# A change to a kernel

A Trainium2 kernel in raw Bass. Each change is traced through the code before it is run; then its result is given, and at the end why.

## The inputs

From the reference program:

~~~python
D_MODEL = 1024
BATCH = 1
SEQ = 256
DEPTH = 2
D_MIX = D_MODEL
HG_HEADS = 4
HG_WIDTH = D_MIX // 4
HG_HEAD_DIM = HG_WIDTH // HG_HEADS
HG_KEY_DIM = 64
HG_CHUNK = 16
LRU_WIDTH = D_MIX // 4
LRU_BLOCKS = 4
LRU_BLOCK_DIM = LRU_WIDTH // LRU_BLOCKS
CONV_WIDTH = 4
LRU_C = 8.0
DA_WIDTH = D_MIX - HG_WIDTH - LRU_WIDTH
DA_HEADS = 4
DA_HEAD_DIM = DA_WIDTH // (2 * DA_HEADS)
Q_BLOCK = 128
D_FF = 3584
N_EXPERTS = 8
TOP_K = 2
N_DENSE = (DEPTH + 1) // 2
N_MOE = DEPTH // 2
DN_ALPHA = (2.0 * DEPTH) ** 0.25
DN_BETA = (8.0 * DEPTH) ** -0.25
EPS = 1e-5
PROJ_SIZES = (HG_HEADS * HG_KEY_DIM, HG_HEADS * HG_KEY_DIM, HG_WIDTH, HG_WIDTH,
              LRU_WIDTH, LRU_WIDTH, DA_WIDTH, DA_WIDTH, DA_WIDTH)
PROJ_SPLITS = tuple(sum(PROJ_SIZES[:i + 1]) for i in range(len(PROJ_SIZES) - 1))
D_PROJ = sum(PROJ_SIZES)
kernel_name = 'hybrid_hgrn2_rglru_diffattn_moe_deepnorm'
~~~

The reference program's inputs, by name, type and shape:

~~~text
x: float32 [1, 256, 1024]
w_in: float32 [2, 1024, 3072]
w_out: float32 [2, 1024, 1024]
hg_lb_logits: float32 [2, 256]
hg_norm_g: float32 [2, 256]
lru_conv_w: float32 [2, 4, 256]
lru_conv_b: float32 [2, 256]
lru_wa: float32 [2, 4, 64, 64]
lru_ba: float32 [2, 256]
lru_wx: float32 [2, 4, 64, 64]
lru_bx: float32 [2, 256]
lru_lambda: float32 [2, 256]
da_lq1: float32 [2, 64]
da_lk1: float32 [2, 64]
da_lq2: float32 [2, 64]
da_lk2: float32 [2, 64]
da_norm_g: float32 [2, 512]
ln1_g: float32 [2, 1024]
ln1_b: float32 [2, 1024]
ln2_g: float32 [2, 1024]
ln2_b: float32 [2, 1024]
ffn_wg: float32 [1, 1024, 3584]
ffn_wu: float32 [1, 1024, 3584]
ffn_wd: float32 [1, 3584, 1024]
router_w: float32 [1, 1024, 8]
moe_wg: float32 [1, 8, 1024, 3584]
moe_wu: float32 [1, 8, 1024, 3584]
moe_wd: float32 [1, 8, 3584, 1024]
~~~

## The kernel

This version passes the check below. Parts that the changes do not touch are left out, as marked.

~~~python
import math
from contextlib import ExitStack
import concourse.bass as bass
from concourse import mybir
P = 128
SLOT_RAW = 3
SLOT_SPLIT = 3
AHEAD = 3
PIECE = 2048
FAR = -3.0e38
def decoder_trunk(nc, x, w_in, w_out, hg_lb_logits, hg_norm_g, lru_conv_w, lru_conv_b, lru_wa, lru_ba,
                  lru_wx, lru_bx, lru_lambda, da_lq1, da_lk1, da_lq2, da_lk2, da_norm_g,
# ... lines 13 to 16 left out
    _, SEQ, D = x.shape
    DEPTH = w_in.shape[0]
    TB = SEQ // P
    DC = D // P
    NCOL = w_in.shape[2] // 256
    F = ffn_wg.shape[2]
    FB = F // 512
    E = moe_wg.shape[1]
    TOP_K = 2
    HALF = P // 2
# ... lines 27 to 37 left out
    OUT_ORDER = [1, 0, 2, 3]
    N_MIX = NCOL + len(OUT_ORDER)
    N_FFN = 6 * FB
    MIX0 = [l * (N_MIX + N_FFN) for l in range(DEPTH)]
    DENSE0 = MIX0[0] + N_MIX
# ... lines 43 to 48 left out
    TURN = N_FFN // FB
# ... lines 50 to 52 left out
    with ctx:
        def sb(name, shape, dt=f32, where=ctx):
            return where.enter_context(nc.sbuf_tensor(name, shape, dt))
        def sem(name):
            return ctx.enter_context(nc.semaphore(name))
# ... lines 58 to 62 left out
        mixT_hi = sb("mixT_hi", [P, DC * SEQ], f32r)
# ... lines 64 to 66 left out
        mixT_lo = sb("mixT_lo", [P, DC * SEQ], f32r)
        actT_lo = sb("actT_lo", [P, DC * SEQ], f32r)
        raw = ring_t[0:SLOT_RAW]
        norm_gb = sb("norm_gb", [P, 2, D])
# ... lines 71 to 74 left out
        before = sb("before", [P, P], bf16)
# ... lines 76 to 102 left out
        stats = sb("stats", [P, TB, 2, 6])
        mean_var = sb("mean_var", [P, TB, 2])
        std = sb("std", [P, TB])
        rstd = sb("rstd", [P, TB])
# ... lines 107 to 152 left out
        hid_sig = sb("hid_sig", [P, 1024])
        hid = sb("hid0", [P, 1024])
        hid1 = sb("hid1", [P, 512])
        hid2 = [hid[:, 0:512], hid1[:, :]]
# ... lines 157 to 195 left out
        def last_bank(t, h):
            return bank[3 if t + h == 0 else 4 + 2 * t + h]
        bank = [ctx.enter_context(nc.psum_tensor(f"bank{k}", [P, 512], f32)) for k in range(8)]
        full = [sem(f"full{k}") for k in range(SLOT_RAW)]
        got = [sem(f"got{k}") for k in range(RING)]
        got_once = [sem(f"got_once{k}") for k in range(ONCE)]
        hi_ready, lo_ready, used = sem("hi_ready"), sem("lo_ready"), sem("used")
        x_in = [sem(f"x_in{t}") for t in range(TB)]
        vec_in, gate_in, lam_in, norm_in, rw_in, stored = [
# ... lines 205 to 212 stand in the diff
        xc_ready, gates_done, act_lru, tanh_done, root_in, root_done, gelu_in, gelu_sig, lru_out, lru_hi = [
            sem(n) for n in ("xc_ready gates_done act_lru tanh_done root_in root_done gelu_in gelu_sig "
                             "lru_out lru_hi").split()]
        score_done, score_taken, max_done, prob_done, ratio_done, w_done, wT_done, wT_taken = [
            sem(n) for n in "score_done score_taken max_done prob_done ratio_done w_done wT_done wT_taken".split()]
        hpv_done, hsq_done, hms_done, hstd_done, hgate_done, hout_done, hT_done, hT_hi_ready, mix_lo = [
            sem(n) for n in "hpv_done hsq_done hms_done hstd_done hgate_done hout_done hT_done hT_hi_ready mix_lo".split()]
# ... lines 220 to 226 stand in the diff
            sem(n) for n in "routed_done rank_done items_done xs_done xs_free".split()]
        m_pick, m_pickT, m_pick_out, m_slot, m_gath, m_xg_tok, m_xgT, m_xg_hi, m_xg_lo, m_back, m_acc = [
            sem(n) for n in ("m_pick m_pickT m_pick_out m_slot m_gath m_xg_tok m_xgT m_xg_hi m_xg_lo "
                             "m_back m_acc").split()]
        m_silu, m_h, m_T, m_T_hi, m_T_lo, m_y_full, m_y_half = [
            sem(n) for n in "m_silu m_h m_T m_T_hi m_T_lo m_y_full m_y_half".split()]
        dve_step, act_step, pool_step = sem("dve_step"), sem("act_step"), sem("pool_step")
        def ring(c, turns=0):
            return c % SLOT_RAW, c % SLOT_SPLIT, 16 * (c // SLOT_RAW + 1) + 16 * (TURN // SLOT_RAW) * turns, c + TURN * turns
        actT = [t[:, :].rearrange("p (c t) -> p c t", c=DC) for t in (actT_hi, actT_lo)]
        xg_hi, xg_lo = actT_lo[:, 0:DC * P], actT_lo[:, DC * P:2 * DC * P]
        hT_hi, hT_lo = mixT_lo[:, 0:8 * P], mixT_lo[:, 8 * P:16 * P]
# ... lines 239 to 243 left out
        parts = part_t + w_lo + [actT_hi, mixT_hi]
# ... lines 245 to 253 left out
        def early(c, i):
# ... lines 255 to 265 left out
        mixT = [t[:, :].rearrange("p (c t) -> p c t", c=DC) for t in (mixT_hi, mixT_lo)]
        x_whole_t = ring_t[SLOT_RAW + AHEAD + SLOT_SPLIT][:, :].rearrange("p (c t) -> p c t", c=DC)
        def x_whole_part(q):
            return x_whole_t[:, 4 * (q % 2):4 * (q % 2) + 4, q // 2 * P:(q // 2 + 1) * P]
# ... lines 270 to 285 left out
        def _(sp):
# ... lines 287 to 315 left out
            def load_piece(c, i, src, flat=False, first=False):
# ... lines 317 to 319 left out
                if not first or k >= 2 * RING + ONCE:
                    sp.wait_ge(used, c + N_FFN * i - RING + 1)
                elif k >= RING + ONCE:
                    sp.wait_ge(used, c - RING - ONCE + 1)
# ... lines 324 to 424 left out
        def _(pool):
# ... lines 426 to 445 left out
            for n in range(2 * DEPTH):
                g, b = ((ln1_g, ln1_b), (ln2_g, ln2_b))[n % 2]
                if n:
                    pool.wait_ge(norm_used, n)
                if n == 2 * DEPTH - 1:
                    pool.wait_ge(xs_free, 1)
                pool.dma_start(norm_gb[:, 0, :], g[n // 2:n // 2 + 1, :].to_broadcast((P, D))).then_inc(norm_in, 16)
                pool.dma_start(norm_gb[:, 1, :], b[n // 2:n // 2 + 1, :].to_broadcast((P, D))).then_inc(norm_in, 16)
# ... lines 454 to 499 left out
        def _(pe):
            def product(o, a, b, first, last):
                pe.matmul(o, a[0], b[0], start=first, stop=False, skip_group_check=True)
                pe.matmul(o, a[1], b[0], start=False, stop=False, skip_group_check=True)
                return pe.matmul(o, a[0], b[1], start=False, stop=last, skip_group_check=True)
            def piece(c, width, turns=0):
                _, k, _, n = ring(c, turns)
                pe.wait_ge(lo_ready, n + 1)
                return [t[:, :].rearrange("p (c n) -> p c n", n=width) for t in (w_hi[k], w_lo[k])]
            def keep_clock(k, times, width=512):
                for _ in range(times):
                    pe.matmul(bank[k][:, 0:width], zeros[:, :], keep[0][:, 0:width] if width > P else zeros[:, :],
                              start=True, stop=True)
            def add_zero(k, times):
                for _ in range(times):
                    pe.matmul(bank[k][:, :], zeros[:, :], keep[0][:, :], start=False, stop=False,
                              skip_group_check=True)
            def add_residual(first, t, h, start=False):
                pe.matmul(bank[first + 2 * t + h][:, :], ident_alpha[:, :], xres[:, t, h * 512:(h + 1) * 512],
                          start=start, stop=False, skip_group_check=True)
            def transpose_x(n):
# ... lines 521 to 531 stand in the diff
                    else:
                        pe.wait_ge(x_ready, 2 * TB * (n - 1) + q + 1)
                    for c in range(4):
                        last = pe.transpose(bank[q][:, c * P:(c + 1) * P],
                                            xres[:, t, (4 * h + c) * P:(4 * h + c + 1) * P], ident[:, :])
# ... lines 537 to 546 stand in the diff
                    for c in range(4):
                        last = pe.transpose(bank[q][:, c * P:(c + 1) * P],
                                            xres[:, q // 2, (4 * (q % 2) + c) * P:(4 * (q % 2) + c + 1) * P], ident[:, :])
                    last.then_inc(xT_done, 1)
                def logits(t, chunks):
                    for c in chunks:
                        last = pe.matmul(bank[5 + t][:, 0:E], x_whole_t[:, c, t * P:(t + 1) * P], rw[:, c, :],
                                         start=c == 0, stop=c == DC - 1, skip_group_check=True)
# ... lines 555 to 561 stand in the diff
                turn(2)
                turn(3)
                keep_clock(7, 2)
                pe.wait_ge(x_whole, 3)
                logits(1, range(4))
                pe.wait_ge(x_whole_end, 1)
                logits(1, range(4, DC)).then_inc(logit_done, 1)
            def project(l, j):
                w = piece(MIX0[l] + j, 256)
# ... lines 571 to 579 stand in the diff
                        else:
                            a = [t[:, c, g * P:(g + 1) * P] for t in w]
                            b = [t[:, c, :] for t in actT]
                        last = product(bank[j % 4][:, g * 256:(g + 1) * 256], a, b, c == 0, c == DC - 1)
                last.then_inc(used, 1)
# ... lines 585 to 621 left out
            def scores(l, r):
                if r == 0:
                    pe.wait_ge(taken, NCOL * l + 9)
# ... lines 625 to 627 left out
                for h in range(2 if r < 2 else DA_HEADS):
                    for m in range(2):
                        rows = slice(64 * m, 64 * m + 64)
                        if r < 2:
                            last = pe.matmul(bank[6 + m][:, h * 256:(h + 1) * 256], dq[rows, 2 * r + h, P:2 * P],
                                             dk[rows, 2 * r + h, :], start=True, stop=True)
                        else:
# ... lines 635 to 667 stand in the diff
                    for u in range(4):
                        head = 2 * (u % 2) + u // 2
# ... lines 670 to 677 left out
                    last = pe.transpose(bank[k][:, h * P:(h + 1) * P], w[:, h, :], ident[:, :])
                last.then_inc(wT_done, 1)
# ... lines 680 to 687 stand in the diff
                    if j == 0 and l == 0:
                        pe.wait_ge(vec_in, 16 * 8)
                        pe.transpose(bank[7][:, 0:N_VEC], vec_rows[:, :], ident[0:N_VEC, 0:N_VEC]).then_inc(vecT_done, 1)
                    if j == 3 and l == 0:
                        pe.wait_ge(consts2, 1)
                        pe.wait_ge(lam_done, 1)
                        pe.matmul(bank[7][:, 0:DEPTH], ones[0:1, :], lam_one[:, :], start=True,
# ... lines 695 to 700 left out
                        scores(l, 2)
                    if j == 4:
# ... lines 703 to 709 stand in the diff
                pe.wait_ge(w_done, 3 * l + 2)
                transpose_weights(6, prob1[:, 0, :, P:2 * P])
                transpose_weights(7, prob1[:, 0, :, 0:P])
                add_residual(0, 0, 0)
# ... lines 714 to 733 left out
                pe.wait_ge(mix_lo, 4 * l + 2)
# ... lines 735 to 739 left out
                                            dout[:, t, h * P:(h + 1) * P], ident[:, :])
                last.then_inc(dT_done, 1)
# ... lines 742 to 775 stand in the diff
            pe.matmul(bank[4][:, E:2 * E], before[:, :], routed[:, 1, :], start=True, stop=False)
            pe.matmul(bank[4][:, E:2 * E], all_ones[:, :], routed[:, 0, :], start=False, stop=True)
# ... lines 778 to 780 left out
            keep_clock(3, 4)
# ... lines 782 to 793 left out
            def up_full(f, p, m, wide=True):
                for q in range(4 if wide else 2):
# ... lines 796 to 801 left out
                    last.then_inc(used, 1)
            def up_half(c0, m, i, wide=True):
                width = 512 if wide else 256
                for q in range(4 if wide else 2):
                    w = whole_piece(c0 + q, 2 * width, i)
                    for k in range(2 if wide else 4):
                        c = 2 * q + k if wide else 4 * q + k
                        for r in range(2):
                            last = pe.matmul(bank[m][HALF * r:HALF * r + HALF, 0:width],
                                             xh[:, c % 4, HALF * (c // 4):HALF * (c // 4) + HALF],
                                             w[:, k, width * r:width * r + width], start=c == 0, stop=c == DC - 1,
                                             skip_group_check=True, tile_position=(0, HALF * r))
                    last.then_inc(used, 1)
# ... lines 815 to 824 left out
            def down_full(f, p, n, pieces=range(4), first=False):
                pe.wait_ge(m_T_lo, n)
                for d in pieces:
# ... lines 828 to 833 left out
                    last.then_inc(used, 1)
            def down_half(c, n, i, wide=True, first=False, pieces=range(4), hTh=hTh):
                pe.wait_ge(m_T_lo, n)
                for d in pieces if wide else range(2):
# ... lines 838 to 846 left out
                    last.then_inc(used, 1)
# ... lines 848 to 863 left out
            def gather_half(n):
                pe.wait_ge(m_pick, n)
                for t in range(TB):
                    for r in range(2):
                        last = pe.matmul(bank[6][HALF * r:HALF * r + HALF, :], pick[:, t, 0:HALF],
                                         xs[:, t, r * 512:(r + 1) * 512], start=t == 0, stop=t == TB - 1,
                                         skip_group_check=True, tile_position=(0, HALF * r))
# ... lines 871 to 937 left out
            def last_half(i, g):
# ... lines 939 to 954 left out
                for t in range(TB):
                    for h in range(2):
                        rows = slice(HALF * h, HALF * h + HALF)
                        pe.matmul(last_bank(t, h)[:, :], pickT[rows, t * P:(t + 1) * P], y_tok[rows, 0:512],
                                  start=False, stop=True, skip_group_check=True).then_inc(m_back, 1)
# ... lines 960 to 1026 left out
        def _(act):
# ... lines 1028 to 1032 left out
            def hi(c, turns=0):
                slot, k, landed, n = ring(c, turns)
                act.wait_ge(full[slot], landed)
# ... lines 1036 to 1046 stand in the diff
            def norm_std(n, t):
                act.wait_ge(var_done, TB * n + t + 1)
                act.activation(std[:, t:t + 1], mean_var[:, t, 1:2], ACT.Sqrt, bias=eps[:, :]).then_inc(ln_std, 1)
# ... lines 1050 to 1059 left out
            def take_weights(l, n):
                act.wait_ge(wT_done, 3 * l + n + 1)
                act.activation(pairT[:, :, (1, 2, 0)[n], :, :],
                               bank[(6, 7, 5)[n]][:, :].rearrange("p (g h t) -> p g h t", g=2, h=2),
                               ACT.Copy).then_inc(wT_taken, 1)
# ... lines 1065 to 1071 stand in the diff
                    hi(MIX0[l] + j + 3)
                    act.wait_ge(used, MIX0[l] + j + 1)
# ... lines 1074 to 1076 left out
                    if kind == HQ:
                        act.activation(hq[:, :], b[:, :], ACT.Copy)
                        done = act.activation(sig[:, :], b[:, :], ACT.Sigmoid)
                    elif kind == HF:
# ... lines 1081 to 1104 left out
                    done.then_inc(taken, 1)
# ... lines 1106 to 1141 left out
                    if j == 8:
                        act.wait_ge(lru_out, l + 1)
                        act.activation(mixT_hi[:, 2 * SEQ:4 * SEQ], lr[:, :], ACT.Copy).then_inc(lru_hi, 1)
# ... lines 1145 to 1173 left out
                for h in range(DA_HEADS):
                    last = act.activation(mixT_hi[:, (4 + h) * SEQ:(5 + h) * SEQ],
                                          bank[4 + h // 2][:, (h % 2) * SEQ:(h % 2 + 1) * SEQ], ACT.Copy,
                                          scale=da_g[:, 4 * l + h:4 * l + h + 1])
                    if h % 2:
                        last.then_inc(dT_hi_ready, 1)
# ... lines 1180 to 1210 stand in the diff
            act.wait_ge(gap_done, 1)
            act.activation(gates[:, 0, :], gates[:, 3, :], ACT.Exp).then_inc(gap_exp, 1)
            def hi_part(f, p, i):
# ... lines 1214 to 1216 left out
                act.wait_ge(used, c + N_FFN * i - back + 1)
                act.activation(w_hi[(split_count(f, p) - 1) % SLOT_SPLIT][:, :], ring_w[slot_of(c)],
                               ACT.Copy).then_inc(hi_ready, 1)
            def silu_full(n, done, wide=True):
                act.wait_ge(used, done)
# ... lines 1222 to 1225 left out
            def silu_half(n, done, wide=True, first=False):
                act.wait_ge(used, done)
# ... lines 1228 to 1230 left out
                act.activation(hid_sig[:, 0:width], bank[0][:, 0:width], ACT.Silu).then_inc(m_silu, 1)
            def turned_full(n, wide=True):
                act.wait_ge(m_T, n)
                for k in range(2 if wide else 1):
                    act.activation(hT_hi[:, k * 512:(k + 1) * 512], bank[6 + k][:, :], ACT.Copy).then_inc(m_T_hi, 1)
# ... lines 1236 to 1240 left out
            def rows_half(n):
                act.wait_ge(m_gath, n)
                act.activation(xg_tok[:, 0:512], bank[6][:, :], ACT.Copy).then_inc(m_xg_tok, 1)
            def pick_out(n):
                act.wait_ge(m_pickT, n)
                act.activation(picked_next[:, :], bank[3][:, 0:SEQ + 1], ACT.Copy).then_inc(m_pick_out, 1)
            def pick_taken(n):
                act.wait_ge(m_pick_out, n)
                act.activation(pickT[:, :], picked_next[:, 0:SEQ], ACT.Copy)
                act.activation(gate_slot[:, :], picked_next[:, SEQ:SEQ + 1], ACT.Copy).then_inc(m_slot, 1)
            def gathered_full(n):
                act.wait_ge(m_xgT, n)
                for k in range(2):
                    act.activation(xg_hi[:, k * 512:(k + 1) * 512], bank[6 + k][:, :],
                                   ACT.Copy).then_inc(m_xg_hi, 1)
            def output_full(n, done):
                act.wait_ge(used, done)
# ... lines 1258 to 1261 left out
            def output_half(n, done):
                act.wait_ge(used, done)
                act.wait_ge(m_slot, n)
                act.activation(y_tok[:, 0:512], bank[4][:, :], ACT.Copy, scale=gate_slot[:, :]).then_inc(m_y_half, 1)
# ... lines 1266 to 1354 left out
            act.wait_ge(used, SEAM0 + 2 + N_FFN * i)
            act.wait_ge(m_slot, i + 1)
            act.activation(y_tok[:, 0:512], bank[4][:, :], ACT.Copy, scale=gate_slot[:, :]).then_inc(m_y_half, 1)
# ... lines 1358 to 1360 left out
        def _(dve):
            count = [0]
            def step(ins):
                count[0] += 1
                ins.then_inc(dve_step, 1)
                dve.wait_ge(dve_step, count[0])
            def lo(c, turns=0):
                slot, k, _, n = ring(c, turns)
                dve.wait_ge(hi_ready, n + 1)
                dve.tensor_tensor(w_lo[k][:, :], raw[slot][:, :], w_hi[k][:, :].bitcast(f32),
                                  ALU.subtract).then_inc(lo_ready, 1)
            def mark(ins):
                count[0] += 1
                ins.then_inc(dve_step, 1)
                return count[0]
            def xT_lo_part(n, q):
                dve.wait_ge(xT_hi_ready, 2 * TB * n + q + 1)
                dve.tensor_tensor(xT_part(1, q), bank[q][:, :].rearrange("p (c t) -> p c t", c=4),
                                  xT_part(0, q).bitcast(f32), ALU.subtract).then_inc(xT_lo_ready, 1)
            def xT_lo(n):
                for q in range(2 * TB):
# ... lines 1382 to 1415 stand in the diff
                h = 1 << (m - 1)
# ... lines 1417 to 1419 left out
                dve.tensor_tensor(o[:, :, 0, :], edge, v[:, :, 0, :], ALU.subtract)
                dve.tensor_tensor(o[:, :, 1, :], v[:, :, 1, :], edge, ALU.subtract).then_inc(rel_done, 1)
# ... lines 1422 to 1523 left out
            for l in range(DEPTH):
                m0 = MIX0[l]
# ... lines 1526 to 1555 left out
                for j in range(4):
                    made = []
                    for c in range(2):
# ... lines 1559 to 1563 left out
                        else:
                            dve.wait_ge(dve_step, conv_step[c])
# ... lines 1566 to 1568 left out
                dve.wait_ge(dve_step, last)
                dve.sem_inc(xc_ready, 1)
                for m in range(1, HG_LEVELS):
                    if m == 1 and l == 0:
                        dve.wait_ge(lamB_done, 1)
                        dve.tensor_scalar(lam_neg[:, :], bank[7][:, 0:DEPTH], -1.0, None, ALU.mult).then_inc(lam_taken, 1)
# ... lines 1575 to 1579 left out
                    if m == 1:
                        dve.wait_ge(taken, NCOL * l + 4)
# ... lines 1582 to 1598 left out
                    if m == 6:
                        dve.wait_ge(dve_step, scanned)
                        dve.tensor_tensor(lr[:, :], lr[:, :], lgate, ALU.mult).then_inc(lru_out, 1)
                    if m == 7:
                        dve.wait_ge(lru_hi, l + 1)
                        s = slice(2 * SEQ, 4 * SEQ)
                        dve.tensor_tensor(mixT_lo[:, s], lr[:, :], mixT_hi[:, s].bitcast(f32),
                                          ALU.subtract).then_inc(mix_lo, 1)
# ... lines 1607 to 1635 left out
                last.then_inc(mix_lo, 1)
# ... lines 1637 to 1644 left out
                lo(m0 + 15)
                for h in range(DA_HEADS):
                    if h % 2 == 0:
                        dve.wait_ge(dT_hi_ready, 2 * l + h // 2 + 1)
                    s = slice((4 + h) * SEQ, (5 + h) * SEQ)
                    last = dve.scalar_tensor_tensor(mixT_lo[:, s], bank[4 + h // 2][:, (h % 2) * SEQ:(h % 2 + 1) * SEQ],
                                                    da_g[:, 4 * l + h:4 * l + h + 1], mixT_hi[:, s].bitcast(f32),
                                                    ALU.mult, ALU.subtract)
                    if h % 2:
# ... lines 1654 to 1681 stand in the diff
                dve.wait_ge(logit_done, t + 1)
                step(dve.tensor_copy(logit[:, t, :], bank[5 + t][:, 0:E]))
                step(dve.max(best[:, t, :], logit[:, t, :]))
                last = mark(dve.max_index(best_at[:, t, :], best[:, t, :], logit[:, t, :]))
            dve.wait_ge(dve_step, last)
            step(dve.tensor_copy(best_f[:, :, :], best_at[:, :, :]))
            for k in range(TOP_K):
                last = mark(dve.tensor_tensor(hot[:, k, :, :], iota_row[:, 0:E].unsqueeze(1).to_broadcast((P, TB, E)),
                                              best_f[:, :, k:k + 1].to_broadcast((P, TB, E)), ALU.is_equal))
            dve.wait_ge(dve_step, last)
            dve.tensor_tensor(routed[:, :, :], hot[:, 0, :, :], hot[:, 1, :, :], ALU.add).then_inc(routed_done, 1)
            dve.tensor_tensor(gates[:, 3, :], best[:, :, 1], best[:, :, 0], ALU.subtract).then_inc(gap_done, 1)
# ... lines 1694 to 1711 left out
            dve.wait_ge(dve_step, last)
# ... lines 1713 to 1715 left out
            dve.wait_ge(dve_step, last)
# ... lines 1717 to 1732 left out
            def order_overflow():
# ... lines 1734 to 1757 left out
                dve.wait_ge(dve_step, a)
# ... lines 1759 to 1764 left out
            def order_slots():
# ... lines 1766 to 1769 left out
                dve.wait_ge(dve_step, b)
# ... lines 1771 to 1774 left out
            def lo_part(f, p):
                slot = slot_of(at(p))
                dve.wait_ge(hi_ready, split_count(f, p))
                dve.tensor_tensor(ring_lo[slot], ring_w[slot], w_hi[(split_count(f, p) - 1) % SLOT_SPLIT][:, :].bitcast(f32),
                                  ALU.subtract).then_inc(lo_ready, 1)
# ... lines 1780 to 1813 left out
            def accumulate(i, full):
                for q in range(2 * TB):
# ... lines 1816 to 1818 left out
                    dve.tensor_tensor(half(t, h), half(t, h), bank[4 + 2 * t + h][:, :], ALU.add).then_inc(m_acc, 1)
# ... lines 1820 to 1897 left out
            full_item(n_first + 3, 1, slice(LIGHT0, LIGHT0 + 1))
            seam_full_half(n_first + 3, 1)
            half_item(n_first + 4, slice(HEAVY0 + 2, HEAVY0 + 3), iota_row[:, :])
            seam_half_full(n_first + 4, 2)
            full_item(n_first + 5, 2, slice(LIGHT0 + 1, LIGHT0 + 2))
# ... lines 1903 to 1905 left out
            half_block(i, 3)
            turned_half(NB * i + 4, False, hTh=hT_last)
# ... lines 1908 to 1916 stand in the diff
        "lru_wx", "lru_bx", "lru_lambda", "da_lq1", "da_lk1", "da_lq2", "da_lk2", "da_norm_g",
        "ln1_g", "ln1_b", "ln2_g", "ln2_b", "ffn_wg", "ffn_wu", "ffn_wd", "router_w", "moe_wg", "moe_wu", "moe_wd"]
def kernel(**inputs):
# ... lines 1920 to 1924 left out
    for name in _INS:
        a = np.ascontiguousarray(inputs[name])
        arrays[f"in_{name}"] = a
        args.append(nc.dram_tensor(f"in_{name}", a.shape, mybir.dt.from_np(a.dtype), kind="ExternalInput").ap())
    args.append(nc.dram_tensor("out_x", inputs["x"].shape, mybir.dt.float32, kind="ExternalOutput").ap())
# ... lines 1930 to 1932 left out
~~~

## The check

Each version is built for the chip and then run in the instruction-level simulator with its race detector on. The run must end, and the outputs must be finite and agree with the reference within bounds. A version can fail by a data race, a semaphore race, a deadlock, NaN or inf, wrong values, a read of memory that it has not written, or a refusal by the build. The simulator fills memory that was never written with NaN and refuses most reads of bytes that still belong to an earlier tile.

## Change 1, to the kernel above

~~~diff
--- before.py
+++ after.py
@@ -205,8 +205,8 @@
             sem(n) for n in "vec_in gate_in lam_in norm_in rw_in stored".split()]
         consts, consts2, lam_taken, vecT_done, vec_done, lam_exp, lam_done, lamB_done, lx_blank = [
             sem(n) for n in "consts consts2 lam_taken vecT_done vec_done lam_exp lam_done lamB_done lx_blank".split()]
-        early_done, x_ready, xT_done, xT_hi_ready, xT_lo_ready, norm_used = [
-            sem(n) for n in "early_done x_ready xT_done xT_hi_ready xT_lo_ready norm_used".split()]
+        sums_done, x_ready, xT_done, xT_hi_ready, xT_lo_ready, norm_used = [
+            sem(n) for n in "sums_done x_ready xT_done xT_hi_ready xT_lo_ready norm_used".split()]
         taken, f_ready, logf_done, qk_ready, rel_done, exp_done, side_done, level_done, level_taken = [
             sem(n) for n in ("taken f_ready logf_done qk_ready rel_done exp_done side_done "
                              "level_done level_taken").split()]
@@ -220,7 +220,7 @@
         dpv_done, dsq_done, dms_done, dstd_done, dout_done, dT_done, dT_hi_ready = [
             sem(n) for n in "dpv_done dsq_done dms_done dstd_done dout_done dT_done dT_hi_ready".split()]
         soft_ready, decay_done, var_done, ln_std = [sem(n) for n in "soft_ready decay_done var_done ln_std".split()]
-        d_silu, d_h, d_hi, d_lo, dense_early = [sem(n) for n in "d_silu d_h d_hi d_lo dense_early".split()]
+        d_silu, d_h, d_hi, d_lo = [sem(n) for n in "d_silu d_h d_hi d_lo".split()]
         x_whole, x_whole_end, logit_done, gap_done, gap_exp, m_gate = [
             sem(n) for n in "x_whole x_whole_end logit_done gap_done gap_exp m_gate".split()]
         routed_done, rank_done, items_done, xs_done, xs_free = [
@@ -521,11 +521,12 @@
                 for q in range(2 * TB):
                     t, h = q // 2, q % 2
                     if n == 2 and q == TB:
-                        keep_clock(3, 18)
+                        keep_clock(3, 7)
                     if n == 1 and q == TB:
                         add_residual(4, 0, 0, True)
                         add_residual(4, 0, 1, True)
-                        keep_clock(7, 4)
+                    if n and q == TB + 1:
+                        keep_clock(3, 5)
                     if n == 0:
                         pe.wait_ge(x_in[t], 16)
                         pe.wait_ge(consts, 1)
@@ -537,10 +538,20 @@
                     last.then_inc(xT_done, 1)
                 if n == 1:
                     add_residual(4, 1, 0, True)
-                    add_residual(4, 1, 1, True)
-                elif n:
-                    keep_clock(7, 5)
-                pe.wait_ge(xT_lo_ready, 2 * TB * (n + 1) - 1)
+                pe.wait_ge(xT_hi_ready, 2 * TB * (n + 1) - 1)
+                pe.wait_ge(xT_lo_ready, 2 * TB * n + 1)
+            def first_products(o, w, x, n):
+                for part in range(2):
+                    for c in range(4 * part, 4 * part + 4):
+                        if c == 4:
+                            pe.wait_ge(xT_hi_ready, 2 * TB * (n + 1))
+                        for k in range(2):
+                            pe.matmul(o, w(k, c), x(0, c), start=c + k == 0, stop=False, skip_group_check=True)
+                for c in range(DC):
+                    if c % 4 == 0:
+                        pe.wait_ge(xT_lo_ready, 2 * TB * (n + 1) - 1 + c // 4)
+                    last = pe.matmul(o, w(0, c), x(1, c), start=False, stop=c == DC - 1, skip_group_check=True)
+                return last
             def route_x():
                 def turn(q):
                     pe.wait_ge(x_ready, 2 * TB * (2 * DEPTH - 2) + q + 1)
@@ -555,7 +566,7 @@
                     return last
                 turn(0)
                 turn(1)
-                keep_clock(7, 6)
+                keep_clock(7, 8)
                 pe.wait_ge(rw_in, 16)
                 pe.wait_ge(x_whole, 2)
                 logits(0, range(DC)).then_inc(logit_done, 1)
@@ -571,9 +582,11 @@
                 if j >= 4:
                     pe.wait_ge(taken, NCOL * l + j - 3)
                 for g in range(2):
+                    if j == 0 and g == 0:
+                        first_products(bank[0][:, 0:256], lambda k, c: w[k][:, c, 0:P], lambda k, c: actT[k][:, c, :],
+                                       2 * l)
+                        continue
                     for c in range(DC):
-                        if j == 0 and g == 0 and c == 4:
-                            pe.wait_ge(xT_lo_ready, 2 * TB * (2 * l + 1))
                         if ORDER[j] in TOKEN_MAJOR:
                             a = [t[:, c, g * P:(g + 1) * P] for t in actT]
                             b = [t[:, c, :] for t in w]
@@ -635,33 +648,37 @@
                             last = pe.matmul(bank[6 + m][:, h * P:(h + 1) * P], dq[rows, h, 0:P],
                                              dk[rows, h, 0:P], start=True, stop=True)
                 last.then_inc(score_done, 1)
+            def out_half(w, j, c, t, h):
+                d = 2 * OUT_ORDER[j] + c
+                return product(bank[2 * t + h][:, :], [m[:, d, t * P:(t + 1) * P] for m in mixT],
+                               [v[:, c, h * 512:(h + 1) * 512] for v in w], j == 0 and c == 0, j == 3 and c == 1)
             def out_part(w, j, c, t):
-                d = 2 * OUT_ORDER[j] + c
                 for h in range(2):
-                    last = product(bank[2 * t + h][:, :], [m[:, d, t * P:(t + 1) * P] for m in mixT],
-                                   [v[:, c, h * 512:(h + 1) * 512] for v in w],
-                                   j == 0 and c == 0, j == 3 and c == 1)
+                    last = out_half(w, j, c, t, h)
                 return last
             def out_project(l, j, between=None):
                 w = piece(MIX0[l] + NCOL + j, D)
                 for c in range(2):
                     for t in range(TB):
+                        if j == 0 and c == 0:
+                            pe.wait_ge(taken, NCOL * l + (10 if t == 0 else NCOL))
                         last = out_part(w, j, c, t)
                     if c == 0 and between is not None:
                         between(l)
                 last.then_inc(used, 1)
             def out_project_attention(l):
                 for t in range(TB):
-                    for j in (2, 3):
-                        if t == 0:
-                            pe.wait_ge(mix_lo, 4 * l + j + 1)
-                        w = piece(MIX0[l] + NCOL + j, D)
-                        for c in range(2):
-                            last = out_part(w, j, c, t)
-                        if t == 1:
-                            last.then_inc(used, 1)
-                    if t == 0:
-                        last.then_inc(early_done, 1)
+                    for h in range(2):
+                        for j in (2, 3):
+                            if t + h == 0:
+                                pe.wait_ge(mix_lo, 4 * l + j + 1)
+                            w = piece(MIX0[l] + NCOL + j, D)
+                            for c in range(2):
+                                last = out_half(w, j, c, t, h)
+                            if t and h:
+                                last.then_inc(used, 1)
+                        if not (t and h):
+                            last.then_inc(sums_done, 1)
             def hgrn_values(l):
                 pe.wait_ge(level_taken, HG_LEVELS * (l + 1))
                 for t in range(TB):
@@ -680,8 +697,6 @@
             pe.wait_ge(consts, 1)
             keep_clock(7, 40, P)
             for l in range(DEPTH):
-                if l:
-                    keep_clock(3, 18)
                 transpose_x(2 * l)
                 for j in range(NCOL):
                     project(l, j)
@@ -703,7 +718,6 @@
                         if l == 0:
                             pe.wait_ge(lam_taken, 1)
                         lru_gates(l)
-                pe.wait_ge(taken, NCOL * (l + 1))
                 pe.wait_ge(mix_lo, 4 * l + 1)
                 out_project(l, 0, hgrn_values)
                 pe.wait_ge(score_taken, 3 * l + 3)
@@ -742,34 +756,54 @@
                 add_residual(0, 1, 1)
                 add_zero(0, 4)
                 out_project_attention(l)
-                keep_clock(7, 8)
                 if l:
                     route_x()
                     continue
                 transpose_x(2 * l + 1)
-                with pe.Fori(0, FB) as fb:
+                add_residual(4, 1, 1, True)
+                def gate_up(fb):
                     for k in range(4):
                         w = piece(DENSE0 + k, 256, fb)
                         for g in range(2):
+                            if k == 0 and g == 0:
+                                first_products(bank[0][:, 0:SEQ], lambda m, c: w[m][:, c, 0:P],
+                                               lambda m, c: actT[m][:, c, :], 1)
+                                continue
                             for c in range(DC):
-                                if k == 0 and g == 0 and c == 4:
-                                    pe.wait_ge(xT_lo_ready, 4 * TB)
                                 last = product(bank[k][:, g * SEQ:(g + 1) * SEQ],
                                                [t[:, c, g * P:(g + 1) * P] for t in w],
                                                [t[:, c, :] for t in actT], c == 0, c == DC - 1)
                         last.then_inc(used, 1)
+                def down_part(w, h, t, n):
+                    for c in range(2):
+                        last = product(bank[4 + 2 * t + n][:, :], [m[:, 2 * h + c, t * P:(t + 1) * P] for m in mixT],
+                                       [v[:, c, n * 512:(n + 1) * 512] for v in w], False, True)
+                    return last
+                with pe.Fori(0, FB - 1) as fb:
+                    gate_up(fb)
                     for h in range(2):
                         w = piece(DENSE0 + 4 + h, D, fb)
                         pe.wait_ge(d_lo, 2 * fb + h + 1)
                         for t in range(TB):
-                            for c in range(2):
-                                for n in range(2):
-                                    last = product(bank[4 + 2 * t + n][:, :],
-                                                   [m[:, 2 * h + c, t * P:(t + 1) * P] for m in mixT],
-                                                   [v[:, c, n * 512:(n + 1) * 512] for v in w], False, True)
-                            if t == 0:
-                                last.then_inc(dense_early, 1)
+                            for n in range(2):
+                                last = down_part(w, h, t, n)
                         last.then_inc(used, 1)
+                gate_up(FB - 1)
+                ws = []
+                for h in range(2):
+                    ws.append(piece(DENSE0 + 4 + h, D, FB - 1))
+                    pe.wait_ge(d_lo, 2 * (FB - 1) + h + 1)
+                    for n in range(2):
+                        last = down_part(ws[h], h, 0, n)
+                        if h:
+                            last.then_inc(sums_done, 1)
+                for n in range(2):
+                    for h in range(2):
+                        last = down_part(ws[h], h, 1, n)
+                        if n:
+                            last.then_inc(used, 1)
+                    if not n:
+                        last.then_inc(sums_done, 1)
             keep_clock(7, 5)
             pe.wait_ge(routed_done, 1)
             pe.matmul(bank[4][:, 0:E], before[:, :], routed[:, 0, :], start=True, stop=True)
@@ -1036,11 +1070,15 @@
                 if c >= SLOT_SPLIT:
                     act.wait_ge(used, n - SLOT_SPLIT + 1)
                 act.activation(w_hi[k][:, :], raw[slot][:, :], ACT.Copy).then_inc(hi_ready, 1)
-            def xT_hi(n):
-                for q in range(2 * TB):
+            def xT_hi(n, parts=range(2 * TB)):
+                for q in parts:
                     act.wait_ge(xT_done, 2 * TB * n + q + 1)
                     act.activation(xT_part(0, q), bank[q][:, :].rearrange("p (c t) -> p c t", c=4),
                                    ACT.Copy).then_inc(xT_hi_ready, 1)
+            def x_whole_copy(q):
+                act.wait_ge(xT_done, 2 * TB * (2 * DEPTH - 1) + q + 1)
+                act.activation(x_whole_part(q), bank[q][:, :].rearrange("p (c t) -> p c t", c=4),
+                               ACT.Copy).then_inc(x_whole, 1)
             def exps(l, m):
                 act.wait_ge(rel_done, 8 * l + m)
                 act.activation(rel[m % 2][:, :], rel[m % 2][:, :], ACT.Exp).then_inc(exp_done, 1)
@@ -1065,7 +1103,7 @@
             for l in range(DEPTH):
                 if l == 0:
                     hi(0)
-                xT_hi(2 * l)
+                    xT_hi(0)
                 for c in range(2 if l else 1, 3):
                     hi(MIX0[l] + c)
                 for j in range(NCOL):
@@ -1180,31 +1218,37 @@
                 if l == 0:
                     hi(DENSE0)
                 norm_std(2 * l, 0)
-                if l == 0:
-                    hi(DENSE0 + 1)
-                norm_std(2 * l, 1)
                 if l:
-                    for q in range(3):
-                        act.wait_ge(xT_done, 2 * TB * (2 * l + 1) + q + 1)
-                        act.activation(x_whole_part(q), bank[q][:, :].rearrange("p (c t) -> p c t", c=4),
-                                       ACT.Copy).then_inc(x_whole, 1)
+                    x_whole_copy(0)
+                    norm_std(2 * l, 1)
+                    x_whole_copy(1)
+                    x_whole_copy(2)
                     continue
-                xT_hi(2 * l + 1)
-                with act.Fori(0, FB) as fb:
-                    def hidden(h):
-                        act.wait_ge(used, DENSE0 + 2 * h + 2 + TURN * fb)
-                        act.activation(hid_sig[:, 0:512], bank[2 * h][:, :], ACT.Silu).then_inc(d_silu, 1)
-                        act.wait_ge(d_h, 2 * fb + h + 1)
-                        act.activation(mixT_hi[:, h * 512:(h + 1) * 512], hid2[h], ACT.Copy).then_inc(d_hi, 1)
+                hi(DENSE0 + 1)
+                xT_hi(1, (0,))
+                norm_std(0, 1)
+                xT_hi(1, (1, 2, 3))
+                def hidden(fb, h):
+                    act.wait_ge(used, DENSE0 + 2 * h + 2 + TURN * fb)
+                    act.activation(hid_sig[:, 0:512], bank[2 * h][:, :], ACT.Silu).then_inc(d_silu, 1)
+                    act.wait_ge(d_h, 2 * fb + h + 1)
+                    act.activation(mixT_hi[:, h * 512:(h + 1) * 512], hid2[h], ACT.Copy).then_inc(d_hi, 1)
+                def blocks(fb):
                     for k in range(2, 5):
                         hi(DENSE0 + k, fb)
-                    hidden(0)
+                    hidden(fb, 0)
                     hi(DENSE0 + 5, fb)
-                    hidden(1)
+                    hidden(fb, 1)
                     hi(DENSE0 + 6, fb)
+                with act.Fori(0, FB - 1) as fb:
+                    blocks(fb)
                     hi(DENSE0 + 7, fb)
-                for t in range(TB):
-                    norm_std(1, t)
+                blocks(FB - 1)
+                norm_std(1, 0)
+                hi(DENSE0 + 7, FB - 1)
+                xT_hi(2, (0,))
+                norm_std(1, 1)
+                xT_hi(2, (1, 2, 3))
             act.wait_ge(x_ready, 2 * TB * (2 * DEPTH - 1))
             for t in range(TB):
                 act.activation(xs[:, t, :], xres[:, t, :], ACT.Copy).then_inc(xs_done, 1)
@@ -1382,34 +1426,36 @@
                     xT_lo_part(n, q)
             def half(t, h):
                 return xres[:, t, h * 512:(h + 1) * 512]
-            def norm_statistics(n, t, first):
-                for h in range(2):
-                    last = mark(dve.bn_stats(stats[:, t, h, :], bank[first + 2 * t + h][:, :]))
+            def norm_half(t, h, sums):
+                return mark(dve.bn_stats(stats[:, t, h, :], sums(t, h)[:, :]))
+            def norm_mean(t, last):
                 dve.wait_ge(dve_step, last)
                 dve.bn_aggr(mean_var[:, t, :], stats[:, t, :, :].rearrange("p a b -> p (a b)")).then_inc(var_done, 1)
             def norm_apply(n, t, sums):
                 dve.wait_ge(norm_in, 32 * (n + 1))
                 dve.wait_ge(var_done, TB * n + t + 1)
-                made = [mark(dve.scalar_tensor_tensor(half(t, h), sums(t, h)[:, :],
-                                                      mean_var[:, t, 0:1],
-                                                      norm_gb[:, 0, h * 512:(h + 1) * 512], ALU.subtract, ALU.mult))
-                        for h in range(2)]
-                dve.wait_ge(ln_std, TB * n + t + 1)
-                r = mark(dve.reciprocal(rstd[:, t:t + 1], std[:, t:t + 1]))
-                dve.wait_ge(dve_step, r)
                 for h in range(2):
+                    made = mark(dve.scalar_tensor_tensor(half(t, h), sums(t, h)[:, :], mean_var[:, t, 0:1],
+                                                         norm_gb[:, 0, h * 512:(h + 1) * 512], ALU.subtract, ALU.mult))
+                    if h == 0:
+                        dve.wait_ge(ln_std, TB * n + t + 1)
+                        made = mark(dve.reciprocal(rstd[:, t:t + 1], std[:, t:t + 1]))
+                    dve.wait_ge(dve_step, made)
                     dve.scalar_tensor_tensor(half(t, h), half(t, h), rstd[:, t:t + 1],
                                              norm_gb[:, 1, h * 512:(h + 1) * 512], ALU.mult,
                                              ALU.add).then_inc(x_ready, 1)
-            def residual_norm(n, first, early, early_count, count_used):
+            def residual_norm(n, first, count_used):
                 def sums(t, h):
                     return bank[first + 2 * t + h]
-                dve.wait_ge(early, early_count)
-                norm_statistics(n, 0, first)
-                norm_apply(n, 0, sums)
-                dve.wait_ge(used, count_used)
-                norm_statistics(n, 1, first)
-                norm_apply(n, 1, sums)
+                for t in range(TB):
+                    for h in range(2):
+                        if t and h:
+                            dve.wait_ge(used, count_used)
+                        else:
+                            dve.wait_ge(sums_done, 3 * n + 2 * t + h + 1)
+                        last = norm_half(t, h, sums)
+                    norm_mean(t, last)
+                    norm_apply(n, t, sums)
                 dve.wait_ge(x_ready, 2 * TB * (n + 1))
                 dve.sem_inc(norm_used, 1)
             def relative(l, m):
@@ -1654,28 +1700,32 @@
                         last.then_inc(mix_lo, 1)
                 if l == 0:
                     lo(DENSE0)
-                residual_norm(2 * l, 0, early_done, l + 1, m0 + N_MIX)
+                residual_norm(2 * l, 0, m0 + N_MIX)
                 if l:
                     continue
                 xT_lo(2 * l + 1)
                 lo(DENSE0 + 1)
-                with dve.Fori(0, FB) as fb:
-                    def hidden(h):
-                        dve.wait_ge(d_silu, 2 * fb + h + 1)
-                        dve.tensor_tensor(hid2[h], hid_sig[:, 0:512], bank[2 * h + 1][:, :], ALU.mult).then_inc(d_h, 1)
-                        dve.wait_ge(d_hi, 2 * fb + h + 1)
-                        s = slice(h * 512, (h + 1) * 512)
-                        dve.tensor_tensor(mixT_lo[:, s], hid2[h], mixT_hi[:, s].bitcast(f32),
-                                          ALU.subtract).then_inc(d_lo, 1)
+                def hidden(fb, h):
+                    dve.wait_ge(d_silu, 2 * fb + h + 1)
+                    dve.tensor_tensor(hid2[h], hid_sig[:, 0:512], bank[2 * h + 1][:, :], ALU.mult).then_inc(d_h, 1)
+                    dve.wait_ge(d_hi, 2 * fb + h + 1)
+                    s = slice(h * 512, (h + 1) * 512)
+                    dve.tensor_tensor(mixT_lo[:, s], hid2[h], mixT_hi[:, s].bitcast(f32),
+                                      ALU.subtract).then_inc(d_lo, 1)
+                def blocks(fb):
                     for k in range(2, 5):
                         lo(DENSE0 + k, fb)
-                    hidden(0)
+                    hidden(fb, 0)
                     lo(DENSE0 + 5, fb)
-                    hidden(1)
+                    hidden(fb, 1)
                     lo(DENSE0 + 6, fb)
+                with dve.Fori(0, FB - 1) as fb:
+                    blocks(fb)
                     lo(DENSE0 + 7, fb)
-                residual_norm(1, 4, dense_early, 2 * FB, DENSE0 + N_FFN)
+                blocks(FB - 1)
+                residual_norm(1, 4, DENSE0 + N_FFN)
                 xT_lo(2)
+                lo(DENSE0 + 7, FB - 1)
             dve.wait_ge(xT_done, 4 * TB * DEPTH)
             dve.tensor_copy(x_whole_part(3), bank[3][:, :].rearrange("p (c t) -> p c t", c=4)).then_inc(x_whole_end, 1)
             for t in range(TB):
@@ -1908,9 +1958,8 @@
             for t in range(TB):
                 for h in range(2):
                     dve.wait_ge(m_back, 4 * i + 2 * t + h + 1)
-                    last = mark(dve.bn_stats(stats[:, t, h, :], last_bank(t, h)[:, :]))
-                dve.wait_ge(dve_step, last)
-                dve.bn_aggr(mean_var[:, t, :], stats[:, t, :, :].rearrange("p a b -> p (a b)")).then_inc(var_done, 1)
+                    last = norm_half(t, h, last_bank)
+                norm_mean(t, last)
             for t in range(TB):
                 norm_apply(3, t, last_bank)
 _INS = ["x", "w_in", "w_out", "hg_lb_logits", "hg_norm_g", "lru_conv_w", "lru_conv_b", "lru_wa", "lru_ba",
~~~

### Trace

1. The hunks in order.
   - Semaphores: `early_done` becomes `sums_done`, and `dense_early` is dropped.
   - `transpose_x`: `keep_clock(3, 18)` becomes 7 at n 2, q 2. `keep_clock(7, 4)` goes at n 1, and `keep_clock(3, 5)` comes for every nonzero n at q 3. The end waits change, and `first_products` is added.
   - `route_x`: bank 7 filler goes from 6 to 8.
   - `project`: j 0, g 0 uses `first_products` on bank 0.
   - `out_half`, `out_part`, `out_project`, `out_project_attention`: banks 0-3, with `taken`, `used` and `sums_done`.
   - PE main: fillers and a `taken` wait removed. The dense loop runs FB - 1 trips and its last trip is peeled, on banks 0-7.
   - ACT: `xT_hi` takes parts, `x_whole_copy` is added, and the std, split and dense orders change.
   - DVE: the norm is divided by half, the dense loop is peeled, and the closing norm uses the helpers.

2. Do the `sums_done` counts meet their waits? The attention part increments unless `t and h`: (0,0), (0,1), (1,0), three per layer. The peeled dense trip increments at h 1 for n 0 and 1, then once after n 0 of t 1, again three. The waits are `3 * n + 2 * t + h + 1`: 1, 2, 3 for n 0; 4, 5, 6 for n 1; 7, 8, 9 for n 2. The fourth half waits on `used`. Attention raises `used` twice at t 1, h 1, and dense raises it twice at n 1. All the increments come from PE in order, so this closes.

3. Is the earlier `taken` release safe? `PROJ_SIZES` sums to 3072, so NCOL is 12. Projections go to `bank[j % 4]`. Banks 0 and 1 last hold j 8 and 9, covered by `NCOL * l + 10`. Banks 2 and 3 hold j 10 and 11, covered by `NCOL * l + NCOL`. At c 0 the t 0 product touches banks 0 and 1, and t 1 touches 2 and 3. Closed.

4. Does `first_products` read parts before they exist? Part q is token block q // 2 and chunk half q % 2. Chunks 0-3 need q 0 and 2, and `xT_hi_ready` at `2 * TB * (n + 1) - 1` covers q 0, 1, 2. Chunks 4-7 wait for the full count. The low loop waits for one less than the full count at c 0, and for the full count at c 4. Bank 0 is written only after `xT_lo_ready, 2 * TB * n + 1`, by which time DVE has finished reading bank 0 for part 0. The terms are hi*hi, lo*hi and hi*lo, with `start` only at the first. Group g 1 uses other columns and starts after g 0 is complete, so the cleared bits do no harm. Closed.

5. Now `transpose_x(1)` against the first norm, with SEQ 256 and TB 2. DVE calls `residual_norm(0, 0, ...)`, whose `sums(t, h)` is `bank[first + 2 * t + h]`. For t 0 that is banks 0 and 1; for t 1 it is banks 2 and 3.
   The new `norm_apply` runs, for h 0: a read of the sum, the reciprocal, then the final `scalar_tensor_tensor` with `.then_inc(x_ready, 1)`. Only then, for h 1, does it read `sums(t, 1)`. The old form read both sums before its first `x_ready` increment.
   For t 1: `x_ready` reaches 3 when half (1, 0) is done, and the read of bank 3 for half (1, 1) follows it.

6. PE side, n 1, TB 2:
   - q 0: waits `x_ready` 1, transposes into bank 0. DVE read bank 0 before that increment, so this is ordered.
   - q 1: waits 2, writes bank 1, whose sum was read before increment 2. Ordered.
   - q 2: residual matmuls to banks 4 and 5 read `xres[:, 0, ...]`, complete at 2. It then waits 3 and writes bank 2, read before increment 3. Ordered.
   - q 3: `if n and q == TB + 1: keep_clock(3, 5)` stands before `pe.wait_ge(x_ready, 2 * TB * (n - 1) + q + 1)`, the wait for 4.

7. Does anything order those five matmuls after the DVE read of bank 3? `keep_clock` writes `bank[k][:, 0:width]` with k 3, width 512 and `start=True`: the whole bank, as zeros. The latest DVE fact PE holds is `x_ready` at 3. The read of bank 3 by the h 1 `scalar_tensor_tensor` comes after increment 3 in DVE order, and its completion is visible to PE only through `x_ready` 4. The q 2 transposes between wait on nothing further, and `sums_done` is a signal from PE. The body of `transpose_x` is wholly printed, so no hidden wait remains. The access pair is unordered. The Trainium skill's PSUM page says that TensorE writing and VectorE reading one bank and quadrant together is a collision, and that banks must be guarded by semaphores. If PE lands first, DVE also reads zeros as the sum.

8. Does the same line fail at n 2? There `residual_norm(1, 4, ...)` reads banks 4-7, while bank 3 was last the second up product, read before `d_lo`, for which PE waited. Bank 3 is free there. The `keep_clock(3, 7)` at q 2 is also safe. The fault is confined to n 1, where `n and` lets the filler in.

9. Could something stop earlier? ACT order in layer 0 is `hi(DENSE0)`, `norm_std(0, 0)`, `hi(DENSE0 + 1)`, `xT_hi(1, (0,))`, `norm_std(0, 1)`. `hi(DENSE0 + 1)` needs `used` at DENSE0 - 1, raised by PE without ACT's help. `xT_hi` part 0 needs `xT_done` 5, which needs `x_ready` 1, from half (0, 0). DVE therefore reaches half (1, 0) without a cycle.

10. The peeled dense end: `hi(DENSE0 + 7, FB - 1)` has count MIX0[1] + 1 and waits for `used` MIX0[1] - 1, raised by the first down piece at its last product. It follows `norm_std(1, 0)`, and no cycle arises. `lo(DENSE0 + 7, FB - 1)` comes after `xT_lo(2)`, and PE's piece 0 does not need it. The removed bank 7 fillers carry no wait. In `route_x`, bank 3 is touched only by `turn(3)` after `x_ready` 12. These close.

11. Weighing: steps 2 to 4, 9 and 10 give no fault. Steps 5 to 7 give a write of bank 3 by PE that no semaphore orders after DVE's read of the same bank, on every schedule and before any output is compared. Wrong values would be its consequence. The forecast is a data race on PSUM bank 3 in the first layer's `transpose_x(1)`.

Verdict before the run: it fails with a data race (chance of passing: 4 in 100).

### Result

The version failed with a data race.

~~~text
PsumBankConflict: PSUM bank conflict (core 0): PE WRITE(bank3) and the earlier DVE READ(bank3) both use PSUM bank 3, partitions 0-31, and nothing orders them: the earlier instruction is DVE instruction #177 and engine PE is only synchronized with DVE instructions through #176.
Prior Instruction I-10638 : DVE TensorScalarPtr out=[dt.float32@xres_set+1536:[[2048, 128], [1, 512]]] in=[dt.float32@bank3_set:[[512, 128], [1, 512]], dt.float32@mean_var_set+2:[[4, 128], [1, 1]], dt.float32@norm_gb_set+512:[[2048, 128], [1, 512]]] op0=AluOpType.subtract reverse0=False op1=AluOpType.mult reverse1=False apply_transpose=False is_tensor_scalar_addr=False is_scalar_tensor_tensor=True is_tensor_tensor_scan=False negate_second_output=False  update:S[dve_step]++1
Current Instruction I-3794 :  PE Matmult out=[dt.float32@bank3_set:[[512, 128], [1, 512]]] in=[dt.bfloat16@keep0_set:[[512, 128], [1, 512]], dt.bfloat16@zeros_set:[[128, 128], [1, 128]]] start_tensor_calc=True stop_tensor_calc=True tile_size=(128, 128) tile_position=(0, 0) 
~~~

## Trying a fix

Trace steps 5 to 7 already found this. DVE #177 is the `norm_apply` read of bank 3 for half (1, 1), writing `xres` at offset 1536; PE, synchronized only through #176, writes bank 3 from `keep_clock(3, 5)`. At n 1 the filler needs a bank outside 0-3; bank 7 served before.

~~~diff
--- before.py
+++ after.py
@@ -527,5 +527,5 @@
                         add_residual(4, 0, 1, True)
                     if n and q == TB + 1:
-                        keep_clock(3, 5)
+                        keep_clock(7 if n == 1 else 3, 5)
                     if n == 0:
                         pe.wait_ge(x_in[t], 16)
~~~

At n 1 the norm reads banks 0-3, so bank 7 is free; the earlier version put `keep_clock(7, 4)` there, and `add_residual(4, 1, 1, True)` starts that bank afresh later. At n 2 the norm reads banks 4-7, so bank 3 stays. No count or semaphore changes. The filler keeps its place before the last turn. What remains is a fault hidden later in the peeled dense end or `first_products`, though the waits there recount correctly. Chance of passing: 86 in 100.

The patched version passed the check.

The run confirms that with the filler on bank 7 at n 1 and bank 3 at n 2 the whole check passes; the patched version was not run on a chip. That the earlier readers of bank 7 are finished by then rests partly on left-out lines. What is printed in support is that the version before the change wrote bank 7 with `keep_clock(7, 8)` straight after `out_project_attention` and with `keep_clock(7, 4)` at n 1, and passed. The patch cures the fault: it adds no wait and gives up no part of the change. Moving the filler below the wait for `x_ready` 4 would also order it, but it would then no longer run during that wait.

## Why change 1 failed

The deciding rule is in the Trainium skill's PSUM page: two engines on one bank and quadrant must be ordered by a semaphore, whatever the addresses. Before the change no filler wrote bank 3 at n 1, and the old `norm_apply` read both sums of a token block before its first `x_ready` increment, so `x_ready` at 3 would have covered bank 3 as well. By that page an overlap on a chip would raise a collision error and can give wrong data.

The trace in hindsight. The forecast was right. Step 7 decided it, resting on steps 5 and 6, which hold. The recounts of `sums_done`, `taken`, `xT_done` 5 and the split wait of MIX0[1] - 1 hold too. The patched version agrees with step 8's claim that bank 3 is free at n 2, since it keeps the filler there. Its pass also bears out the closings of steps 2 to 4, 9 and 10 in the simulator.

To carry over. When a consumer's steps are interleaved so that its progress signal fires earlier, recheck every access ordered by that signal, filler matmuls included. A filler placed before a wait is protected only by the waits before it, so name the last access to its PSUM bank by another engine, read or write, and the wait that covers it.
